# A change to a kernel

A Trainium2 kernel in raw Bass. Each change is traced through the code before it is run; then its result is given, and at the end why.

## The inputs

From the reference program:

~~~python
D_MODEL = 1024
BATCH = 1
SEQ = 1024
DEPTH = 1
DEC_BATCH = 8
DEC_SEQ = 4
PAST_LEN = 4096
PAGE_SIZE = 128
EPS = 1e-6
M_HEADS = 4
M_HD = 128
M_DIM = M_HEADS * M_HD
M_CONV = 4
M_CHUNK = 64
N_HEADS = 8
N_KV = 2
N_HPG = N_HEADS // N_KV
N_HD = 64
N_DIM = N_HEADS * N_HD
CMP_BLK = 32
SEL_BLK = 64
TOPK = 16
WINDOW = 512
SEL_QBLK = 64
WIN_QBLK = 128
FORCE_SCORE = 1e4
NB = 32
MAX_DIST = 1024
MEM_LEN = 256
X_HEADS = 4
X_HD = D_MODEL // X_HEADS
D_FF = 2816
F_CONV = 3
IN_SIZES = (M_DIM, M_DIM, M_HEADS, M_HEADS, M_DIM, N_DIM, 2 * N_KV * N_HD, 2 * N_KV * N_HD, 2 * N_KV * N_HD, 3 * N_HEADS, D_MODEL, D_MODEL)
IN_DIM = 3 * M_DIM + 2 * M_HEADS + N_DIM + 6 * N_KV * N_HD + 3 * N_HEADS + 2 * D_MODEL
kernel_name = 'hybrid_mlstm_nsa_decoder_step'
~~~

The reference program's inputs, by name, type and shape:

~~~text
x_prompt: float32 [1, 1024, 1024]
x_sample: float32 [8, 4, 1024]
mem_prompt: float32 [1, 256, 1024]
cache_nsa_kv: float32 [1, 320, 128, 4, 2, 64]
cache_win_kv: float32 [1, 8, 512, 2, 2, 64]
state_mlstm_C: float32 [1, 8, 4, 128, 128]
state_mlstm_n: float32 [1, 8, 4, 128]
state_mlstm_m: float32 [1, 8, 4]
state_mlstm_conv: float32 [1, 8, 3, 512]
state_ffn_conv: float32 [1, 8, 2, 2816]
cache_mem_kv: float32 [1, 8, 256, 2, 4, 256]
page_table: int32 [8, 32]
rel_bias: float32 [32, 8]
norms: float32 [1, 6, 1024]
w_in: float32 [1, 1024, 4896]
m_gate_b: float32 [1, 2, 4]
m_conv_w: float32 [1, 4, 512]
m_conv_b: float32 [1, 512]
m_wq: float32 [1, 4, 128, 128]
m_wk: float32 [1, 4, 128, 128]
m_norm: float32 [1, 4, 128]
cmp_w1: float32 [1, 2, 2048, 64]
cmp_w2: float32 [1, 2, 64, 64]
cmp_pe: float32 [1, 2, 32, 64]
w_up_m: float32 [1, 512, 1024]
w_up_n: float32 [1, 512, 1024]
w_out: float32 [1, 1024, 1024]
x_wq: float32 [1, 1024, 1024]
x_wkv: float32 [1, 1024, 2048]
x_wo: float32 [1, 1024, 1024]
f_wu: float32 [1, 1024, 2816]
f_wg: float32 [1, 1024, 2816]
f_wd: float32 [1, 2816, 1024]
f_conv_w: float32 [1, 3, 2816]
f_conv_b: float32 [1, 2816]
~~~

## The kernel

This version passes the check below. Parts that the changes do not touch are left out, as marked.

~~~python
from contextlib import ExitStack, contextmanager
import concourse.bass as bass
import numpy as np
from concourse import mybir
F32 = mybir.dt.float32
I32 = mybir.dt.int32
F32R = mybir.dt.float32r
ACT = mybir.ActivationFunctionType
ALU = mybir.AluOpType
AX = mybir.AxisListType
ds = bass.ds
P = 128
D = 1024
KD = D // P
TP = 1024
NTILE = TP // P
NSEQ, TS = 8, 4
NS = NSEQ * TS
T = TP + NS
# ... lines 20 to 23 left out
NH, HD = 8, 64
NPAIR = NH // 2
# ... lines 26 to 30 left out
NPAGE = PAST // PAGE
NBUCKET, MAX_DIST = 32, 1024
MEM = 256
# ... lines 34 to 39 left out
N_VSEL, N_VWIN, N_IG, N_FG, N_GN, N_END = 0, 128, 256, 260, 264, 288
TOKW = 1312
Q_KCMP, Q_KSEL, Q_KWIN = 8, 10, 11
NFEAT = 12
def high_part(nc, high, x):
    return nc.vector.tensor_copy(high, x)
def low_part(engine, low, x, high):
    return engine.tensor_tensor(low, x, high.bitcast(F32), ALU.subtract)
# ... lines 48 to 56 left out
        ins = nc.tensor.matmul(out, w[a], x[b], start=first and n == 0, stop=last and n == 2)
# ... lines 58 to 76 left out
    last = [n for n in numbers if n + 1 not in numbers]
# ... lines 78 to 96 left out
def front(nc, A, K, consts, gains, pages, x, high, low, wlow, extra, ring, tokm, tokn, zm, zn, zhalf, hm, cw, gb, sm, psum):
# ... lines 98 to 111 left out
    with stage(nc, "front") as (ctx, sem):
# ... lines 113 to 121 left out
        S = {m: sem(m) for m in names}
# ... lines 123 to 332 left out
        def _(ve):
# ... lines 334 to 374 left out
            gates, conv = Chain(ve, S["gate_steps"]), Chain(ve, S["conv_steps"])
# ... lines 376 to 409 left out
def mlstm(nc, A, O, K, N, zm, hm, cw, wqk, tokm, tokn, sm, pages, psum):
# ... lines 411 to 413 left out
    with stage(nc, "mlstm") as (ctx, sem):
# ... lines 415 to 435 left out
        S = {n: sem(n) for n in names}
# ... lines 437 to 452 left out
        def _(sp):
# ... lines 454 to 458 left out
            sp.dma_start(O["s_mconv"], xs[:, :, :, TS:TS + 3]).then_inc(S["stored"], 16)
            sp.wait_ge(S["conv_kept"], 16)
            sp.dma_start(N["C"][:, :, :, :], A["s_C0"]).then_inc(N["C_ahead"], 16)
            first_sequence(sp, range(0, NPAGE, 2), N["kv_ahead"])
            sp.wait_ge(S["finished"], 3)
            sp.dma_start(O["p_C"], Ct[:, :, :]).then_inc(S["stored"], 16)
            sp.dma_start(O["p_n"], cn[:, :]).then_inc(S["stored"], 16)
            sp.dma_start(O["p_m"], mc[0:1, NTILE, :]).then_inc(S["stored"], 16)
# ... lines 467 to 562 left out
            nc.tensor.matmul(psum[:, GATE, 320:320 + R], K["last"][:, :], m1[:, :], start=True, stop=True)
            nc.tensor.matmul(psum[:, GATE, 320 + R:320 + 2 * R], K["last"][:, :], b[:, 0:NTILE, :].rearrange("p t h -> p (t h)"),
                             start=True, stop=True).then_inc(S["last_ready"], 1)
# ... lines 566 to 593 left out
        def _(act):
# ... lines 595 to 631 left out
            for i in range(NTILE):
# ... lines 633 to 635 left out
                if i + 3 == NTILE:
                    act.wait_ge(S["conv_ready"], 1)
                    nc.scalar.activation(hm[:, :, TP:T], hm[:, :, TP:T], ACT.Silu).then_inc(S["silu_done"], 1)
            act.wait_ge(S["square_ready"], 1)
            nc.scalar.activation(fac[:, :], fac[:, :], ACT.Sqrt).then_inc(S["root_ready"], 1)
            for i in range(NTILE):
                act.wait_ge(S["turned"], i + 1)
                nc.scalar.activation(hm[:, :, i * P:(i + 1) * P], row4(i % 2), ACT.Copy).then_inc(S["h_stored"], 1)
        @block.vector
        def _(ve):
            ch, conv, run, tail = (Chain(ve, S[k]) for k in ("steps", "conv_steps", "run_steps", "tail"))
            def convolve_sample():
                for c in range(4):
                    nc.vector.tensor_copy(xs[:, c, :, 3:3 + TS], zm[:, c, TP:T].rearrange("p (b t) -> p b t", t=TS)).then_inc(S["staged"], 1)
# ... lines 650 to 659 left out
                nc.vector.tensor_copy(hm[:, :, TP:T].rearrange("p c (b t) -> p c b t", t=TS), ys[:, :, :, :]).then_inc(S["conv_ready"], 1)
# ... lines 661 to 758 left out
STRIPW, CSTRIPW, WSTRIPW = TP, NCMP + 4 * (NTILE - 1), WIN + P
# ... lines 760 to 770 left out
def states_and_blocks(nc, A, O, K, N, zn, hm, tokm, sm, pages, ring, tile_at, spare, psum):
    NB = PAST // CB
    with stage(nc, "sab") as (ctx, sem):
# ... lines 774 to 782 left out
        place, limit = spare
# ... lines 784 to 790 left out
        w2, pb = dead("w2", [P, 2, P]), dead("pb", [P, 8])
# ... lines 792 to 814 left out
        S = {n: sem(n) for n in names}
# ... lines 816 to 818 left out
        last = NTILE
# ... lines 820 to 837 left out
        def turn_pairs(copy, kv):
            for g in range(2):
                for odd in range(2):
                    copy(pairs[odd * HD:(odd + 1) * HD, kv, g, 0:NPR],
                         zn[g * HD:(g + 1) * HD, Q_KCMP - 4 + kv, odd:TP:2]).then_inc(S["turned_pairs"], 1)
        @block.sync
        def _(sp):
# ... lines 845 to 854 left out
            for g in range(2):
                sp.dma_start(ring[:, g, :], bias_source(A, NPAIR * g)).then_inc(S["strip_loaded"], 16)
# ... lines 857 to 860 left out
            sp.dma_start(O["s_C"], C[:, :, :, :]).then_inc(S["stored"], 16)
            sp.wait_ge(S["norm_ready"], 1)
            sp.dma_start(O["s_n"], n8[:, :, :]).then_inc(S["stored"], 16)
            sp.dma_start(O["s_m"], sl8[:, MH:2 * MH]).then_inc(S["stored"], 16)
# ... lines 865 to 870 left out
        def _(pe):
# ... lines 872 to 890 left out
            def own_first(kv):
                if kv == 0:
                    pe.wait_ge(N["w1_ahead"], 16)
# ... lines 894 to 905 left out
            def first(n, kv):
                if kv == 0 and n == 0:
                    pe.wait_ge(N["kv_ahead"], 16 * NPAGE // 2)
                    pe.wait_ge(N["kv_ahead_soft"], 16 * NPAGE // 2)
# ... lines 910 to 927 left out
            def scores():
# ... lines 929 to 931 left out
                mm.then_inc(S["scores_ready"], 1)
# ... lines 933 to 935 left out
            def from_state(heads):
                pe.wait_ge(N["C_ahead"], 16)
# ... lines 938 to 1061 left out
        def _(ve):
# ... lines 1063 to 1066 left out
            def blocks(n):
                ve.wait_ge(S["layer2_ready"], n + 1)
                nc.vector.tensor_copy(N["kc"][:, n, :], psum[:, 2, 0:NB])
                nc.vector.tensor_copy(N["vc"][:, n, :], psum[:, 2, P:2 * P]).then_inc(S["copied"], 1)
# ... lines 1071 to 1106 left out
            nc.vector.tensor_copy(pb[:, 0:2], psum[:, 0:2, NCMP]).then_inc(S["bias_ready"], 1)
            ve.wait_ge(S["scores_ready"], 1)
# ... lines 1109 to 1119 left out
            nc.vector.tensor_copy(N["vcmp"], psum[:, 2, P:2 * P]).then_inc(S["copied"], 1)
# ... lines 1121 to 1159 left out
    last = list(x.ap[-1])
# ... lines 1161 to 1163 left out
CMPC, TAILC = 1024, 1152
BW = TAILC + NS
# ... lines 1166 to 1168 left out
def sparse_items():
# ... lines 1170 to 1172 left out
    after = dict(zip(gaps, own))
    after[2, 0], after[3, NTILE - 1] = (CLOSE, 0, 0), (CLOSE, 1, 0)
    items = []
    for p in range(NPAIR):
        items += [(CMP, p, 0)]
        for t in range(NTILE):
            items += [(SEL, p, t), (SLIDE, p, t)]
# ... lines 1180 to 1186 stand in the diff
    NBUF = 3
    FIRST, REST = slice(0, 2), slice(2, None)
    CH = 4 * PAGE
    LASTC = CHUNKS - 1
    NBLK = PAST // SB
    CMPK, WINK, NK = CHUNKS, CHUNKS + 1, CHUNKS + 2
    chunk_items = [u for u in range(U) if items[u][0] == PAGES]
    chunk_of = {u: m for m, u in enumerate(chunk_items)}
    has_tail = lambda u: items[u][0] == PAGES and items[u][2] in (WINDOW, LASTC)
    def keys(u):
        br, p, t = items[u]
        first = 0 if br == SEL else max(0, t - WIN // P)
        return first, (t + 1 - first) * P
    def widths(u):
        br = items[u][0]
# ... lines 1202 to 1208 stand in the diff
            return []
        if br in (CMP, OWN_BLOCKS):
            return [2]
        if br == PAGES:
            return [2, 0] if has_tail(u) else [2]
# ... lines 1214 to 1219 stand in the diff
    softmaxed = [u for u in range(U) if items[u][0] in (CMP, SEL, SLIDE, PAGES, OWN_BLOCKS)]
    nth = {u: n for n, u in enumerate(softmaxed)}
    scaled = [u for u in range(U) if items[u][0] in (CMP, SEL, SLIDE)]
    scaled_nth = {u: n for n, u in enumerate(scaled)}
    tiled = [u for u in range(U) if items[u][0] in (SEL, SLIDE, PAGES)]
    order = {u: n for n, u in enumerate(tiled)}
    between = [u for u in range(U) if items[u][0] in (OWN_BLOCKS, PAGES, CLOSE)]
# ... lines 1227 to 1232 stand in the diff
        strip = lambda p: strip1[:, :, :] if p % 2 else ring[:, :, :]
        wstrip, cstrip = sb("wstrip", [P, 2, 2, WSTRIPW]), sb("cstrip", [P, 2, 2, CSTRIPW])
        pb = sb("p", [P, NBUF, 2, TP])
        pt = sb("pt", [P, 2, NTILE, 2, P])
        pc, pct = sb("pc", [P, 2, NTILE, NCMP]), sb("pct", [P, 4, P])
        cm, cs, cg = sb("cm", [P, 2, NTILE]), sb("cs", [P, 2, NTILE]), sb("cg", [P, 2, NPAIR, NTILE])
        nm, sums, rs = sb("nm", [P, NBUF, 2, 2]), sb("sums", [P, NBUF, 2]), sb("rs", [P, NBUF, 2])
        kv1 = sb("kv1", [P, 4, 2 * CH])
        kv1_at = nc.sbuf_base - 4 * 4 * 2 * CH
        kv = (tile_at("na_kv0", [P, 4, 2 * CH], hm_at), kv1)
        onehot = tile_at("na_onehot", [P, BW], kv1_at)
# ... lines 1244 to 1246 left out
        bias = tile_at("na_bias", [P, BW], cmp_at)
        spc = tile_at("na_spc", [P, 2, P], cmp_at + 4 * BW)
        spt = tile_at("na_spt", [P, 4, P], cmp_at + 4 * (BW + 2 * P))
        row_token = tile_at("na_row_token", [NS, 2, P], kv1_at + 4 * BW)
        qf = sb("qf", [P, 2, P])
        far, tails, tailb, kept4 = sb("far", [P, 2, NBLK]), sb("tails", [P, 4, NS]), sb("tailb", [P, 2, NS]), sb("kept4", [P, TS])
        imp, top, bmask = sb("imp", [P, 2, NBLK + 1]), sb("top", [P, 2, 16]), sb("bmask", [P, 2, NBLK + 1])
        scm, scs = sb("scm", [P, 2]), sb("scs", [P, 2])
        snm, first_nm, ssums = sb("snm", [P, 2, NK]), sb("first_nm", [P, 1]), sb("ssums", [P, 2, NK])
        wt, fac, least, tot = sb("wt", [P, 2, NK]), sb("fac", [P, 2, NK]), sb("least", [P, 2]), sb("tot", [P, 2])
        pv, wpv, acc = sb("pv", [P, CHUNKS, P]), sb("wpv", [P, 4, P]), sb("acc", [P, P])
# ... lines 1258 to 1265 stand in the diff
        block = ctx.enter_context(nc.Block())
        logits_done = lambda u: pieces_of[u][-1] + 1
        SP_PAGES, POOL_PAGES = [(b, p) for b in (0, 1) for p in range(4)], [(b, p) for b in (2, 3) for p in range(4)]
        chunk = lambda m: items[chunk_items[m]]
        hard = lambda m: 16 * (4 if chunk(m)[2] == WINDOW else len(SP_PAGES))
        soft = lambda m: 16 * (0 if chunk(m)[2] == WINDOW else len(POOL_PAGES))
        filled = lambda m, size: sum(size(j) for j in range(m % 2, m + 1, 2))
        def slot_free(eng, m):
# ... lines 1274 to 1277 left out
            else:
                eng.wait_ge(S["scores_ready"], logits_done(at[OWN_BIAS, 0, 0]))
        def load(eng, m, mine, done):
            _, s, c = chunk(m)
            page = [eng.value_load(pages[0:1, i:i + 1], min_val=0, max_val=N["n_pool"] - 1)
# ... lines 1283 to 1288 left out
        def _(sp):
# ... lines 1290 to 1297 left out
            def load_strip(p):
                for g in range(2):
                    sp.dma_start(strip(p)[:, g, :], bias_source(A, p + NPAIR * g)).then_inc(strip_loaded[p % 2], 16)
# ... lines 1301 to 1304 left out
            sp.dma_start(A["hm_spill"], hm).then_inc(S["hm_kept"], 16)
            sp.dma_start(O["zkv"], zn[:, 4:8, :]).then_inc(S["zkv_kept"], 16)
            sp.dma_start(O["winp"], A["winp"]).then_inc(S["kept"], 16)
            sp.dma_start(O["tkv"], tokn[:, :, 0:2 * P]).then_inc(S["kept"], 16)
            load_chunk(0)
            load_strip(1)
            for u in range(U):
# ... lines 1312 to 1314 left out
                if br == CMP and p:
                    sp.wait_ge(S["logits_ready"], logits_done(at[SLIDE, p - 1, NTILE - 1]))
                    if p + 1 < NPAIR:
                        load_strip(p + 1)
                    else:
                        sp.dma_start(first_merge_unit(ring), A["w_merge"][0][:, 0:MERGE_UNIT]).then_inc(S["ahead_loaded"], 16)
                if br == PAGES:
# ... lines 1322 to 1324 left out
                    elif m % 2 == 0:
                        slot_free(sp, m)
                        sp.dma_start(hm, A["hm_spill"]).then_inc(S["hm_back"], 16)
            sp.wait_ge(S["hm_back"], 16)
            sp.wait_ge(S["ahead_loaded"], 16)
            sp.wait_ge(S["zkv_kept"], 16)
            sp.wait_ge(S["kept"], 32)
        @block.gpsimd
        def _(pool):
            def other_strips(p):
# ... lines 1335 to 1337 left out
                nc.gpsimd.tensor_copy(wstrip[:, p % 2, :, P:WSTRIPW], backwards(strip(p)[:, :, 0:WIN]))
                nc.gpsimd.tensor_tensor(wstrip[:, p % 2, :, 0:P], backwards(strip(p)[:, :, WIN:WSTRIPW]),
                                        K["wmask"].unsqueeze(1).to_broadcast([P, 2, P]), ALU.add).then_inc(S["wstrip_ready"], 1)
            nc.gpsimd.memset(cstrip[:, :, :, NCMP:CSTRIPW], NEG).then_inc(S["cstrip_ready"], 1)
            other_strips(0)
            for t in range(NTILE):
                nc.gpsimd.tensor_copy(cg[:, :, :, NTILE - 1 - t].rearrange("p g i -> p (g i)"),
                                      gates[:, t, CMP:3 * NH:3]).then_inc(S["gates_ready"], 1)
# ... lines 1346 to 1352 stand in the diff
                if br == PAGES and chunk_of[u] + 2 < len(chunk_items):
                    load(pool, chunk_of[u] + 2, POOL_PAGES, kv_soft)
        @block.tensor
        def _(pe):
            def page_keys(m, b):
                x = kv[m % 2][:, b, :]
# ... lines 1359 to 1362 left out
            def scores(u):
# ... lines 1364 to 1374 left out
                for n in pieces_of[u]:
# ... lines 1376 to 1379 left out
                    if br == OWN_BIAS:
# ... lines 1381 to 1389 left out
                        last.then_inc(S["scores_ready"], 1)
                        continue
                    if br == OWN_BLOCKS:
                        for s in range(2):
                            for b in range(4):
                                r = slice(b * 32, (b + 1) * 32)
                                nc.tensor.matmul(psum[r, bank, s * P:(s + 1) * P], qf[:, s, r], N["kc"][:, 4 * s + b, :], start=True, stop=True)
                        for k, feature in enumerate((Q_KWIN, Q_KSEL)):
                            for s in range(2):
                                last = nc.tensor.matmul(psum[:, bank + 1, (2 * k + s) * NS:(2 * k + s + 1) * NS], qf[:, s, :],
                                                        zn[:, feature - 4, TP:T], start=True, stop=True)
                        last.then_inc(S["scores_ready"], 1)
                        continue
                    if br == PAGES:
                        for b in range(4):
                            r = slice(b * 32, (b + 1) * 32)
# ... lines 1406 to 1411 stand in the diff
                            out = psum[:, bank + g, 0:w]
                            if br == CMP:
                                t = NTILE - 1 - j
# ... lines 1415 to 1421 stand in the diff
                    last.then_inc(S["scores_ready"], 1)
            def turn(u, some):
                br, p, t = items[u]
                if br in (OWN_BIAS, CLOSE):
                    return
                if some == FIRST:
# ... lines 1428 to 1460 left out
            def between_tiles(u):
# ... lines 1462 to 1466 left out
                if br == CLOSE:
                    pe.wait_ge(S["acc_ready"], s + 1)
# ... lines 1469 to 1492 left out
            def values(u):
# ... lines 1494 to 1498 left out
                k0, nk = keys(u)
                if br == SEL:
# ... lines 1501 to 1506 left out
                    pe.wait_ge(S["copied"], turns_of[at[CMP, p, 0]][-1] + 1)
# ... lines 1508 to 1529 left out
        def _(act):
            def exp(u):
# ... lines 1532 to 1539 left out
                act.wait_ge(S["logits_ready"], logits_done(u))
# ... lines 1541 to 1546 left out
                if br == PAGES:
# ... lines 1548 to 1551 left out
                    if t == LASTC:
                        act.wait_ge(S["least_ready"], p + 1)
                        nc.scalar.activation(wt[:, p, 0:CHUNKS], snm[:, p, 0:CHUNKS], ACT.Exp, bias=least[:, p:p + 1], scale=-1.0
                                             ).then_inc(S["weight_ready"], 1)
# ... lines 1556 to 1561 left out
            def copies(u, some):
                br, p, t = items[u]
                if some == FIRST:
                    if br in (SEL, SLIDE, PAGES) and order[u] >= 2:
                        act.wait_ge(S["pv_ready"], order[u] - 1)
                    if br == CMP and p:
                        act.wait_ge(S["pv_ready"], order[at[SEL, p - 1, NTILE - 1]] + 1)
# ... lines 1569 to 1587 left out
        def _(ve):
            ch = Chain(ve, S["steps"])
            def negated(out, x, plus, start, least_out):
                return nc.vector.tensor_tensor_reduce(out=out, in0=x, in1=plus, scale=-1.0, scalar=start, op0=ALU.add, op1=ALU.min,
                                                      accum_out=least_out)
            def block_logits(u):
# ... lines 1594 to 1596 left out
                if p:
                    ve.wait_ge(S["turn_ready"], turns_of[at[CMP, p - 1, 0]][-1] + 1)
                ve.wait_ge(S["cstrip_ready"], p + 2)
                ve.wait_ge(S["scores_ready"], n + 1)
# ... lines 1601 to 1607 left out
            def own_bias(u):
                n = pieces_of[u][0]
                bank = 2 * (n % 2)
                ve.wait_ge(S["zkv_kept"], 16)
                ve.wait_ge(S["scores_ready"], n + 1)
# ... lines 1613 to 1615 left out
                ve.wait_ge(S["scores_ready"], n + 1)
# ... lines 1617 to 1626 left out
            def own_logits(u):
                n = pieces_of[u][0]
                bank = 2 * (n % 2)
                ve.wait_ge(S["scores_ready"], n + 1)
# ... lines 1631 to 1633 left out
            def page_logits(u):
# ... lines 1635 to 1641 left out
                ve.wait_ge(S["scores_ready"], n + 1)
# ... lines 1643 to 1661 left out
            def logits(u):
# ... lines 1663 to 1665 left out
                if br in (PAGES, SEL, SLIDE) and order[u] >= NBUF:
                    ve.wait_ge(S["turn_ready"], turns_of[tiled[order[u] - NBUF]][-1] + 1)
                if br in (CMP, OWN_BIAS, OWN_BLOCKS, PAGES):
                    return {CMP: block_logits, OWN_BIAS: own_bias, OWN_BLOCKS: own_logits, PAGES: page_logits}[br](u)
                b = order[u] % NBUF
                if t == 0 and br == SEL and p:
                    ve.wait_ge(strip_loaded[p % 2], 32 * ((p + 1) // 2))
                if br == SLIDE and t == WIN // P:
                    ve.wait_ge(S["wstrip_ready"], p + 1)
                for n in pieces_of[u]:
                    _, i, w = pieces[n]
                    ve.wait_ge(S["scores_ready"], n + 1)
                    if i:
# ... lines 1679 to 1689 stand in the diff
                p = items[u][1]
                ve.wait_ge(S["exp_ready"], nth[u] + 1)
                nc.vector.tensor_reduce(cs[:, :, :], pc[:, :, :, :], AX.X, ALU.add).then_inc(S["cmp_steps"], 1)
                ve.wait_ge(S["cmp_steps"], 5 * p + 3)
                nc.vector.reciprocal(cs[:, :, :], cs[:, :, :]).then_inc(S["cmp_steps"], 1)
                ve.wait_ge(S["gates_ready"], NTILE + 1)
# ... lines 1696 to 1700 left out
            def factors(u):
# ... lines 1702 to 1704 left out
                if br == CMP:
# ... lines 1706 to 1735 left out
            def sum_factors(s):
                ve.wait_ge(S["weight_ready"], s + 1)
# ... lines 1738 to 1745 left out
            def add_values(s):
# ... lines 1747 to 1750 left out
                nc.vector.scalar_tensor_tensor(out=acc[:, :], in0=wpv[:, 2 + s, :], scalar=fac[:, s, WINK:WINK + 1], in1=acc[:, :],
                                               op0=ALU.mult, op1=ALU.add).then_inc(S["acc_ready"], 1)
# ... lines 1753 to 1808 left out
def merge(nc, A, h, high, low, hm, on, x_half, gated, dst_high, dst_low, over, ring, acc):
# ... lines 1810 to 1812 left out
    with stage(nc, "merge") as (ctx, sem):
# ... lines 1814 to 1821 left out
        S = {n: sem(n) for n in names}
# ... lines 1823 to 1827 left out
        def _(sp):
# ... lines 1829 to 1832 left out
            for u, (r, i) in enumerate(units):
# ... lines 1834 to 1843 left out
                if u == n_chunks:
                    for j in range(2):
                        sp.dma_start(ring[:, j, :], A["w_out"][j]).then_inc(S["ahead_loaded"], 16)
            sp.wait_ge(S["ahead_loaded"], 32)
        @block.gpsimd
        def _(pool):
            pool.wait_ge(S["w_high"], 1)
            for c in (slice(GATE, UNIT), slice(0, GATE)):
                low_part(nc.gpsimd, w_lo[:, 0, c], first_merge_unit(ring)[:, c], w_hi[:, 0, c]).then_inc(S["w_low"], 1)
            for u in range(1, len(units)):
                pool.wait_ge(S["w_high"], u + 1)
                low_part(nc.gpsimd, w_lo[:, u % 2, :], w[:, u % 2, :], w_hi[:, u % 2, :]).then_inc(S["w_low"], 1)
        @block.tensor
        def _(pe):
            def gates(u):
# ... lines 1859 to 1892 left out
        def _(act):
            for g in range(NG):
                c = slice(g * GW, (g + 1) * GW)
                nc.scalar.activation(b_high[0][:, :, c], hm[:, :, c], ACT.Copy).then_inc(S["b_high"], 1)
# ... lines 1897 to 1903 left out
            for u, (r, i) in enumerate(units):
                if u == n_chunks:
                    act.wait_ge(S["branch_ready"], u)
                    for k in range(4):
                        nc.scalar.activation(b_high[1][:, k, :], on[:, k, :], ACT.Copy).then_inc(S["b_high"], 1)
# ... lines 1909 to 1918 left out
        def _(ve):
# ... lines 1920 to 1925 left out
            for g in range(NG):
                c = slice(g * GW, (g + 1) * GW)
                ve.wait_ge(S["b_high"], g + 1)
                low_part(nc.vector, b_low[0][:, :, c], hm[:, :, c], b_high[0][:, :, c]).then_inc(S["b_low"], 1)
            for g in range(NG):
                low_columns(nc, ve, low, h, high, slice(g * GW, (g + 1) * GW), KD, g, S["x_high"], S["x_low"])
            for u, (r, i) in enumerate(units):
                if u == n_chunks:
                    for k in range(4):
                        ve.wait_ge(S["b_high"], NG + k + 1)
                        low_part(nc.vector, b_low[1][:, k, :], on[:, k, :], b_high[1][:, k, :]).then_inc(S["b_low"], 1)
# ... lines 1937 to 1940 left out
                if r:
# ... lines 1942 to 1944 left out
                    low_part(nc.vector, dst_low[:, i, :], gate, dst_high[:, i, :]).then_inc(S["parts"], 1)
                if u + 2 < len(units):
                    split_weights(u + 2)
def out_and_query(nc, A, K, gains, high, low, y, x, x_low, qx, half, mem, mem_halves, key_high, key_low, ring, psum):
# ... lines 1949 to 1952 left out
    at = {v: i for i, v in enumerate(order)}
# ... lines 1954 to 1957 left out
    with stage(nc, "oq") as (ctx, sem):
# ... lines 1959 to 1967 left out
        S = {m: sem(m) for m in names}
# ... lines 1969 to 1971 left out
        bank = lambda i: psum[:, i % 6, 0:GW]
# ... lines 1973 to 1977 left out
        def wait_drained(eng, i):
# ... lines 1979 to 1983 left out
            else:
                eng.wait_ge(S["queries_stored"], sum(1 for v, _ in order[:i + 1] if v >= KD))
# ... lines 1986 to 1988 left out
        def _(sp):
# ... lines 1990 to 1995 left out
            for u in range(2, NU):
                load_unit(u)
                if u == KD:
                    sp.dma_start(mem[:, :, :], A["mem"]).then_inc(S["ahead_loaded"], 16)
            for u in range(2):
                wait_w_low(sp, NU - 2 + u)
                sp.dma_start(ring[:, u, :], A["x_wk"][u]).then_inc(S["ahead_loaded"], 16)
            sp.wait_ge(S["ahead_loaded"], 48)
# ... lines 2004 to 2069 left out
        def _(act):
# ... lines 2071 to 2076 left out
            def drain(u, g):
                n = sum(1 for v, _ in order[:at[(u, g)]] if v < KD)
                act.wait_ge(S["steps_done"], a_step(u, g))
                nc.scalar.activation(y[:, u, col(g)], bank(at[(u, g)]), ACT.Copy, scale=gains[:, 1, u:u + 1]).then_inc(S["y_copied"], 1)
                if u == 0:
                    nc.scalar.activation(acc[:, g, :], bank(at[(u, g)]), ACT.Square).then_inc(S["sq_ready"], 1)
                else:
# ... lines 2084 to 2086 left out
                    nc.scalar.activation(sq[:, m % 2, :], bank(at[(u, g)]), ACT.Square).then_inc(S["sq_ready"], 1)
# ... lines 2088 to 2145 left out
            act.wait_ge(S["ahead_loaded"], 48)
# ... lines 2147 to 2149 left out
            for u in range(2):
                nc.scalar.activation(key_high[:, u, :], ring[:, u, :], ACT.Copy).then_inc(S["ahead_high"], 1)
        @block.gpsimd
        def _(pool):
            def weights_low(u):
                pool.wait_ge(S["w_high"], u + 1)
                low_part(nc.gpsimd, half[:, u % 4, 1, :], ring[:, u % 2, :], half[:, u % 4, 0, :]).then_inc(S["w_low_pool"], 1)
# ... lines 2157 to 2159 left out
            low_part(nc.gpsimd, mem_halves[1][:, :, :], mem[:, :, :], mem_halves[0][:, :, :]).then_inc(S["ahead_low"], 1)
            for u in range(2):
                pool.wait_ge(S["ahead_high"], u + 2)
                low_part(nc.gpsimd, key_low[:, u, :], ring[:, u, :], key_high[:, u, :]).then_inc(S["ahead_low"], 1)
        @block.vector
        def _(ve):
            def weights_low(u):
                ve.wait_ge(S["w_high"], u + 1)
                low_part(nc.vector, half[:, u % 4, 1, :], ring[:, u % 2, :], half[:, u % 4, 0, :]).then_inc(S["w_low"], 1)
# ... lines 2169 to 2215 left out
            def drain(u, g):
                ve.wait_ge(S["steps_done"], at[(u, g)] + 1)
                ve.wait_ge(S["row_copied"], g + 1)
                nc.vector.tensor_tensor(qx[:, u - KD, col(g)], bank(at[(u, g)]), row[:, g, :], ALU.mult).then_inc(S["queries_stored"], 1)
# ... lines 2220 to 2278 left out
def memory_keys_values(nc, A, mem, mk, mv, ring_low, key_high, wk, wk_low, wv, wv_low, wv_high, kv, psum):
# ... lines 2280 to 2282 left out
    with stage(nc, "memory") as (ctx, sem):
        names = ("key_ready", "key_kept", "value_ready", "value_kept", "own_loaded", "key_high", "key_low", "wv_high", "wv_low")
        S = {n: sem(n) for n in names}
# ... lines 2286 to 2299 left out
        def _(pe):
            for u in range(KD):
                if u >= 2:
                    pe.wait_ge(S["key_low"], u - 1)
# ... lines 2304 to 2321 left out
        def _(act):
            for u in range(2, KD):
                act.wait_ge(wk_loaded[load_of[u]], 16)
                act.wait_ge(S["key_ready"], u - 1)
                nc.scalar.activation(key_high[:, u % 2, :], wk[:, u - 2, :], ACT.Copy).then_inc(S["key_high"], 1)
# ... lines 2327 to 2332 left out
        def _(ve):
# ... lines 2334 to 2336 left out
            def value_lows(j):
                for k in range(KD):
                    ve.wait_ge(S["wv_high"], KD * j + k + 1)
                    low_part(nc.vector, wv_low[:, j, k, :], wv[:, j, k, :], wv_high[:, KD * j + k, :]).then_inc(S["wv_low"], 1)
# ... lines 2341 to 2344 left out
            for u in range(2, KD):
                ve.wait_ge(S["key_high"], u - 1)
                low_part(nc.vector, wk_low[:, u - 2, :], wk[:, u - 2, :], key_high[:, u % 2, :]).then_inc(S["key_low"], 1)
# ... lines 2348 to 2354 left out
def cross(nc, A, O, K, qx, mk, mv, kv, qz, vo, ox, ring, psum):
    units = [(i, h) for i in range(NTILE) for h in range(XH)]
    U = len(units)
    DC = KD // XH
    NRING, NPB = 4, 3
    KEYS_AT, VALUES_AT, OUT_AT = (4, 12), (20, 28), (23, U - 1)
    with stage(nc, "x") as (ctx, sem):
# ... lines 2362 to 2369 left out
        S = {n: sem(n) for n in names}
# ... lines 2371 to 2373 left out
        def _(sp):
            for n in range(2):
                sp.dma_start(kv[:, n, :], A["mem_k"][n]).then_inc(S["first_loaded"], 16)
            for u in range(2):
                sp.dma_start(ring[:, u, :], A["x_wo"][u]).then_inc(S["ahead_loaded"], 16)
            sp.dma_start(O["mk"], mk[:, :, :]).then_inc(S["stored"], 16)
            sp.dma_start(O["mv"], mv[:, :, :]).then_inc(S["stored"], 16)
            for n in range(NRING, 2 * NSEQ):
                at = (n - NRING) // 4
                if at < 2:
                    sp.wait_ge(S["k_used"], at + 1)
                else:
                    sp.wait_ge(S["s_value_ready"], 2 * (at - 1))
                src = A["mem_k"][n] if n < NSEQ else A["mem_v"][n - NSEQ]
                sp.dma_start(kv[:, n % NRING, :], src).then_inc(loaded[n % NRING], 16)
            sp.wait_ge(S["ahead_loaded"], 32)
# ... lines 2390 to 2503 left out
        def _(ve):
# ... lines 2505 to 2520 left out
            def place(a, half):
# ... lines 2522 to 2560 left out
def feed_forward(nc, A, O, K, gains, ox, high, low, x, y, mid, mid_low, small, extra, spare, ring, tile_at, psum):
# ... lines 2562 to 2570 left out
    at = {v: i for i, v in enumerate(order)}
# ... lines 2572 to 2586 left out
    with stage(nc, "ff") as (ctx, sem):
# ... lines 2588 to 2592 left out
        def place(name, shape):
# ... lines 2594 to 2616 left out
        S = {m: sem(m) for m in names}
# ... lines 2618 to 2620 left out
        bank = lambda v: psum[:, at[v] % 6, 0:GW]
# ... lines 2622 to 2626 left out
        def wait_step(eng, u, g):
            eng.wait_ge(S["steps_done"], at[(u, g)] + 1)
# ... lines 2629 to 2638 left out
        def _(sp):
# ... lines 2640 to 2654 left out
            sp.dma_start(O["p_fconv"], pstate[:, :, :]).then_inc(S["stored"], 16)
            sp.dma_start(O["s_fconv"], state[:, :, :, :]).then_inc(S["stored"], 16)
# ... lines 2657 to 2662 left out
            for g in range(NG):
                for j, p in enumerate(pairs):
                    sp.wait_ge(S["summed3"], 4 * g + j + 1)
                    c = slice(2 * p, 2 * p + 2)
                    sp.dma_start(O["y"][:, c, col(g)], x[:, c, col(g)]).then_inc(S["stored"], 16)
# ... lines 2668 to 2755 left out
        def _(act):
            def input_high(g):
                for k in range(KD):
                    nc.scalar.activation(high[:, k, col(g)], ox[:, k, col(g)], ACT.Copy).then_inc(S["in_high"], 1)
# ... lines 2760 to 2792 left out
            def halves(g, j):
# ... lines 2794 to 2796 left out
                for c in (2 * p, 2 * p + 1):
                    nc.scalar.activation(high[:, c, col(g)], x[:, c, col(g)], ACT.Copy, scale=gains[:, 4, c:c + 1]).then_inc(S["high_ready"], 1)
# ... lines 2799 to 2918 left out
        def _(pool):
            def weights_low(u):
                pool.wait_ge(S["w_high"], u + 1)
                n = depth(u) * P
                low_part(nc.gpsimd, half(u)[:, 1, 0:n], ring[:, u % 2, 0:n], half(u)[:, 0, 0:n]).then_inc(S["w_low"], 1)
# ... lines 2924 to 2926 left out
        def _(ve):
            ch = Chain(ve, S["steps"])
            def weights_low(u):
                ve.wait_ge(S["w_high"], u + 1)
                low_part(nc.vector, half(u)[:, 1, :], ring[:, u % 2, :], half(u)[:, 0, :]).then_inc(S["w_low_dve"], 1)
            def input_low(g):
                for k in range(KD):
                    ve.wait_ge(S["in_high"], KD * g + k + 1)
                    low_part(nc.vector, low[:, k, col(g)], ox[:, k, col(g)], high[:, k, col(g)]).then_inc(S["in_low"], 1)
# ... lines 2936 to 2968 left out
            def lows(g, j):
                p = pairs[j]
                for c in (2 * p, 2 * p + 1):
                    ve.wait_ge(S["high_ready"], KD * g + 2 * j + c % 2 + 1)
                    nc.vector.scalar_tensor_tensor(out=low[:, c, col(g)], in0=x[:, c, col(g)], scalar=gains[:, 4, c:c + 1],
                                                   in1=high[:, c, col(g)].bitcast(F32), op0=ALU.mult, op1=ALU.subtract).then_inc(S["low_ready"], 1)
# ... lines 2975 to 2979 left out
            def convolve(i, g):
# ... lines 2981 to 2988 left out
                if g == NG - 1:
                    nc.vector.tensor_copy(us[:, :, 0:2], state[:, i, :, :])
                    nc.vector.tensor_copy(us[:, :, 2:2 + TS], u[:, TP:T].rearrange("p (b t) -> p b t", t=TS))
                    nc.vector.tensor_copy(pstate[:, i, :], u[:, TP - 2:TP]).then_inc(S["states_kept"], 1)
# ... lines 2993 to 3008 left out
                if g == NG - 1:
                    nc.vector.tensor_copy(cv[:, TP:T].rearrange("p (b t) -> p b t", t=TS), cs[:, :, :]).then_inc(S["conv_ready"], 1)
# ... lines 3011 to 3025 left out
            def first_low(g):
                for k in range(PARTS[0][1]):
                    ve.wait_ge(S["d_high0"], PARTS[0][1] * g + k + 1)
                    low_part(nc.vector, mid_low[:, k, col(g)], mid[:, k, col(g)], down_place(0, k)[:, col(g)]).then_inc(S["d_low0"], 1)
            def next_low(p, k):
                c = PARTS[p][0] + k
                ve.wait_ge(S["d_high"], c - PARTS[0][1] + 1)
                low_part(nc.vector, mid_low[:, c, :], mid[:, c, :], down_place(p, k)).then_inc(S["d_low"], 1)
# ... lines 3034 to 3178 left out
def build(nc, A, O):
    with ExitStack() as ctx:
        K, place = {}, {}
        def sb(name, shape, c=ctx):
# ... lines 3183 to 3187 left out
        psum = ctx.enter_context(nc.psum_tensor("psum", [P, 8, 512], F32))
# ... lines 3189 to 3192 left out
        ring = sb("ring", [P, 2, KD * P])
        pages = ctx.enter_context(nc.sbuf_tensor("pages", [1, NSEQ * NPAGE], I32))
        low = sb("low", [P, KD, T])
        hm, zm = low[:, 0:4, :], low[:, 4:8, :]
        x = low
        late = ctx.enter_context(ExitStack())
        zn = sb("zn", [P, NFEAT - 4, T], late)
        tokn = sb("tokn", [P, NTILE + 1, N_END], late)
        branch_gates = sb("branch_gates", [P, NTILE + 1, 3 * NH], late)
# ... lines 3202 to 3206 left out
        with ExitStack() as c:
            high = c.enter_context(nc.sbuf_tensor("h_high", [P, KD, T], F32R))
            low_h = c.enter_context(nc.sbuf_tensor("h_low", [P, KD, T], F32R))
            extra = c.enter_context(nc.sbuf_tensor("tok_half", [P, 2, 2, 512], F32R))
            front(nc, A, K, consts, gains, pages, zn, high, low_h, over("in_half", "low", [P, 8, 2, 512]), extra, ring, tokm, tokn, zm, zn, over("zn_half", "zn", [P, KD, T]), hm, cw, gb, sm, psum)
        with ExitStack() as c:
            N = {"n_pool": A["pool"].shape[0],
                 "soft": {n: ctx.enter_context(nc.semaphore(n)) for n in ("c0", "c1", "n0", "n1")}}
            N.update({n: ctx.enter_context(nc.semaphore(n)) for n in ("w1_ahead", "C_ahead", "kv_ahead", "kv_ahead_soft")})
            tile_at = lambda name, shape, at: nc.alloc_sbuf_tensor_at(name, shape, F32, offset=at)
            N.update(kv_at=nc.sbuf_base, kv=tile_at("first_pages", [P, NPAGE, 2 * PAGE], nc.sbuf_base),
                     w1=tile_at("block_w1", [P, 2, CB // 2, HD], W1_AT), C=tile_at("sample_C", [P, NSEQ, MH, MD], place["low"] + 4 * 4 * T))
            mlstm(nc, A, O, K, N, zm, hm, cw, heads_weights(ring), tokm, tokn, sm, pages, psum)
            N.update(block_views(tile_at("blocks", [P, BLOCKS_W], place["tokm"])))
            states_and_blocks(nc, A, O, K, N, zn, hm, tokm, sm, pages, ring, tile_at,
                              (place["tokm"] + 4 * BLOCKS_W, place["tokm"] + 4 * NTILE * (C_OG + 512)), psum)
        early.close()
# ... lines 3224 to 3230 stand in the diff
        h = sb("h_again", [P, KD, T])
        h_low = over("h_again_low", "h_again", [P, KD, T])
        high = ctx.enter_context(nc.sbuf_tensor("x_half_high", [P, KD, T], F32R))
        high_at = nc.sbuf_base - 4 * KD * T
        oq_half = nc.alloc_sbuf_tensor_at("oq_half", [P, 4, 2, KD * P], F32R, offset=high_at)
        TILE = 4 * KD * T
        m_at = high_at - 3 * TILE
        assert m_at == place["low"] + TILE
        qx = tile_at("qx", [P, KD, T], m_at)
        merge(nc, A, h, high, h_low, hm, zm, over("branch_half", "low", [P, KD, T]), tile_at("gated", [P, KD, T], m_at),
              m_high, m_low, lambda name, at, shape: nc.alloc_sbuf_tensor_at(name, shape, F32R, offset=at), ring, psum)
        mem = tile_at("mem", [P, KD, MEM], nc.sbuf_base + 4 * (KD * MEM + 2 * D))
        split_at = lambda name, shape, at: nc.alloc_sbuf_tensor_at(name, shape, F32R, offset=at)
        mem_halves = (split_at("mem_high", [P, KD, MEM], high_at), split_at("mem_low", [P, KD, MEM], nc.sbuf_base + 4 * (KD * MEM + 2 * D)))
        key_high = split_at("x_wk_high", [P, 2, KD * P], high_at + 4 * KD * MEM)
        ring_low = split_at("ring_low", [P, 2, KD * P], place["ring"])
        out_and_query(nc, A, K, gains, m_high, m_low, h, x, h_low, qx, oq_half, mem, mem_halves, key_high, ring_low, ring, psum)
# ... lines 3248 to 3292 left out
def lay_out(v):
# ... lines 3294 to 3299 left out
    at, parts = 0, []
# ... lines 3301 to 3374 left out
OUTS = {"y": (P, KD, T), "p_mconv": (P, 4, 3), "s_mconv": (P, 4, NSEQ, 3), "p_C": (P, MH, MD), "p_n": (P, MH),
        "p_m": (1, MH), "s_C": (P, NSEQ, MH, MD), "s_n": (NSEQ, MH, MD), "s_m": (NSEQ, MH), "winp": (NSEQ, P, 2, WIN),
        "mk": (P, KD, MEM), "mv": (P, 2, D), "p_fconv": (P, KF, 2), "s_fconv": (P, KF, NSEQ, 2), "zkv": (P, 4, T), "tkv": (P, NTILE + 1, 2 * P)}
def kernel(**inputs):
# ... lines 3379 to 3383 left out
    A = {n: nc.dram_tensor("in_" + n, a.shape, mybir.dt.from_np(a.dtype), kind="ExternalInput").ap() for n, a in L.items()}
    for n, s in SCRATCH.items():
        A[n] = nc.dram_tensor(n, s, F32, kind="Internal").ap()
    O = {n: nc.dram_tensor("out_" + n, s, F32, kind="ExternalOutput").ap() for n, s in OUTS.items()}
# ... lines 3388 to 3408 left out
~~~

## The check

Each version is built for the chip and then run in the instruction-level simulator with its race detector on. The run must end, and the outputs must be finite and agree with the reference within bounds. A version can fail by a data race, a semaphore race, a deadlock, NaN or inf, wrong values, a read of memory that it has not written, or a refusal by the build. The simulator fills memory that was never written with NaN and refuses most reads of bytes that still belong to an earlier tile.

## Change 1, to the kernel above

~~~diff
--- before.py
+++ after.py
@@ -1180,7 +1180,7 @@
             if (p, t) in after:
                 items += [after[p, t]]
     return items
-def sparse_attention(nc, A, O, K, N, zn, hm, tokn, gates, pages, on, ring, tile_at, hm_at, cmp_at, psum):
+def sparse_attention(nc, A, O, K, N, zn, zn_low, hm, tokn, gates, pages, on, ring, tile_at, split_at, hm_at, cmp_at, psum):
     items = sparse_items()
     at = {x: u for u, x in enumerate(items)}
     U = len(items)
@@ -1202,7 +1202,7 @@
         if br in (OWN_BIAS, OWN_BLOCKS, PAGES, CLOSE):
             return {OWN_BIAS: [512, 512], OWN_BLOCKS: [512], PAGES: [CH], CLOSE: []}[br]
         n = NTILE * NCMP if br == CMP else keys(u)[1]
-        return [min(512, n - c) for c in range(0, n, 512)]
+        return [384, 256] if n == 640 else [min(512, n - c) for c in range(0, n, 512)]
     def turn_sizes(u):
         br = items[u][0]
         if br in (OWN_BIAS, CLOSE):
@@ -1214,6 +1214,7 @@
         n = keys(u)[1] // P
         return [min(2, n - k) for k in range(0, n, 2)]
     pieces = [(u, i, w) for u in range(U) for i, w in enumerate(widths(u))]
+    begin = [sum(widths(u)[:i]) for u, i, _ in pieces]
     pieces_of = [[n for n, x in enumerate(pieces) if x[0] == u] for u in range(U)]
     turns = [(u, 2 * i, m) for u in range(U) for i, m in enumerate(turn_sizes(u))]
     turns_of = [[n for n, x in enumerate(turns) if x[0] == u] for u in range(U)]
@@ -1227,6 +1228,8 @@
     between_nth = {u: n for n, u in enumerate(between)}
     def tiles_before(u):
         return sum(1 for v in range(u) if items[v][0] == SLIDE)
+    split_tiles = [(p, t) for p in range(NPAIR) for t in range(1, NTILE)]
+    split_nth = {v: n for n, v in enumerate(split_tiles)}
     with stage(nc, "nsa") as (ctx, sem):
         sb = lambda n, s: ctx.enter_context(nc.sbuf_tensor("na_" + n, s, F32))
         strip1 = sb("strip1", [P, 2, STRIPW])
@@ -1258,8 +1261,11 @@
         names = ("cstrip_ready", "scores_ready", "logits_ready", "exp_ready", "inverted", "scaled", "turn_ready", "copied",
                  "pv_ready", "on_stored", "gates_ready", "wstrip_ready", "cmp_steps", "kept", "zkv_kept", "hm_kept", "hm_back",
                  "own_loaded", "rel_ready", "q_ready", "steps", "own_pc", "between_ready", "between_kept", "least_ready",
-                 "weight_ready", "acc_ready", "ahead_loaded")
+                 "weight_ready", "acc_ready", "ahead_loaded", "key_high", "key_low", "tile_high", "tile_low")
         S = {n: sem(n) for n in names}
+        keys_at = -(-nc.sbuf_base // 32) * 32
+        key_high, key_low = (split_at(f"na_key_{n}", [P, 2, TP], keys_at + j * 8 * TP) for j, n in enumerate(("high", "low")))
+        tile_high = [split_at("na_tile_high0", [P, P], keys_at + 16 * TP), split_at("na_tile_high1", [P, P], cmp_at + 4 * (BW + 6 * P))]
         kv_loaded = [sem(f"kv_loaded{j}") for j in range(2)]
         strip_loaded = [sem(f"strip_loaded{j}") for j in range(2)]
         kv_soft = [N["soft"][f"n{j}"] for j in range(2)]
@@ -1346,7 +1352,26 @@
             pool.wait_ge(S["gates_ready"], NTILE)
             nc.gpsimd.tensor_scalar(cg[:, :, :, NTILE - 1], cg[:, :, :, NTILE - 1], K["seen"][:, 0:1], None, ALU.mult
                                     ).then_inc(S["gates_ready"], 1)
-            for u in range(U):
+            for f, feature in enumerate((Q_KSEL, Q_KWIN)):
+                x = zn[:, feature - 4, 0:TP]
+                nc.gpsimd.tensor_copy(key_high[:, f, :], x).then_inc(S["key_high"], 1)
+                pool.wait_ge(S["key_high"], f + 1)
+                low_part(nc.gpsimd, key_low[:, f, :], x, key_high[:, f, :]).then_inc(S["key_low"], 1)
+            def split_tile(p, t):
+                n = split_nth[p, t]
+                q = slice(t * P, (t + 1) * P)
+                if t == 1:
+                    pool.wait_ge(S["scores_ready"], logits_done(at[CMP, p, 0]))
+                if n >= 2:
+                    pool.wait_ge(S["scores_ready"], logits_done(at[(SLIDE,) + split_tiles[n - 2]]))
+                nc.gpsimd.tensor_copy(tile_high[n % 2][:, :], zn[:, p, q]).then_inc(S["tile_high"], 1)
+                pool.wait_ge(S["tile_high"], n + 1)
+                low_part(nc.gpsimd, zn_low[:, p, q], zn[:, p, q], tile_high[n % 2][:, :]).then_inc(S["tile_low"], 1)
+            for u in range(-5, U):
+                if u + 5 < U and items[u + 5][0] == SEL and items[u + 5][2]:
+                    split_tile(*items[u + 5][1:])
+                if u < 0:
+                    continue
                 br, p, t = items[u]
                 if br == SEL and t == NTILE - 1 and p + 1 < NPAIR:
                     other_strips(p + 1)
@@ -1406,6 +1431,19 @@
                             last = nc.tensor.matmul(psum[r, bank, :], qf[:, p, r], page_keys(m, b), start=True, stop=True)
                         last.then_inc(S["scores_ready"], 1)
                         continue
+                    if br != CMP and t:
+                        f = 0 if br == SEL else 1
+                        k = slice(keys(u)[0] * P + begin[n], keys(u)[0] * P + begin[n] + w)
+                        pe.wait_ge(S["key_low"], f + 1)
+                        pe.wait_ge(S["tile_low"], split_nth[p, t] + 1)
+                        q = (tile_high[split_nth[p, t] % 2], zn_low[:, p, t * P:(t + 1) * P])
+                        for j, (a, b) in enumerate(((0, 0), (0, 1), (1, 0))):
+                            for g in range(2):
+                                hs = slice(g * HD, (g + 1) * HD)
+                                last = nc.tensor.matmul(psum[:, bank + g, 0:w], q[a][hs, :], (key_high, key_low)[b][hs, f, k],
+                                                        start=(j == 0), stop=(j == 2))
+                        last.then_inc(S["scores_ready"], 1)
+                        continue
                     for j in range(NTILE if br == CMP else 1):
                         for g in range(2):
                             hs = slice(g * HD, (g + 1) * HD)
@@ -1415,7 +1453,7 @@
                                 last = nc.tensor.matmul(out[:, j * NCMP:(j + 1) * NCMP], zn[hs, p, t * P:(t + 1) * P],
                                                         N["kcmp"][hs, :], start=True, stop=True)
                             else:
-                                k0 = keys(u)[0] * P + 512 * i
+                                k0 = keys(u)[0] * P + begin[n]
                                 src = zn[:, (Q_KSEL if br == SEL else Q_KWIN) - 4, :]
                                 last = nc.tensor.matmul(out, zn[hs, p, t * P:(t + 1) * P], src[hs, k0:k0 + w],
                                                         start=True, stop=True)
@@ -1679,11 +1717,11 @@
                         ve.wait_ge(S["logits_ready"], n)
                     for g in range(2):
                         if br == SEL or t < WIN // P:
-                            end = (t + 1) * P - 512 * i
+                            end = (t + 1) * P - begin[n]
                             plus = backwards(strip(p)[:, g, end - w:end])
                         else:
-                            plus = wstrip[:, p % 2, g, 512 * i:512 * i + w]
-                        ins = negated(pb[:, b, g, 512 * i:512 * i + w], psum[:, 2 * (n % 2) + g, 0:w], plus,
+                            plus = wstrip[:, p % 2, g, begin[n]:begin[n] + w]
+                        ins = negated(pb[:, b, g, begin[n]:begin[n] + w], psum[:, 2 * (n % 2) + g, 0:w], plus,
                                       nm[:, b, g, 0:1] if i else -NEG, nm[:, b, g, i:i + 1])
                     ins.then_inc(S["logits_ready"], 1)
             def block_factors(u):
@@ -3224,7 +3262,8 @@
         with ExitStack() as c:
             sb("blocks_kept", [P, BLOCKS_W], c)
             assert place["blocks_kept"] == place["tokm"]
-            sparse_attention(nc, A, O, K, N, zn, hm, tokn, branch_gates, pages, zm, ring, tile_at, place["low"], place["zn"] + 4 * 4 * T, psum)
+            split_at = lambda name, shape, at: nc.alloc_sbuf_tensor_at(name, shape, F32R, offset=at)
+            sparse_attention(nc, A, O, K, N, zn, split_at("zn_low", [P, NFEAT - 4, T], place["zn"]), hm, tokn, branch_gates, pages, zm, ring, tile_at, split_at, place["low"], place["zn"] + 4 * 4 * T, psum)
         late.close()
         m_low = ctx.enter_context(nc.sbuf_tensor("merged_low", [P, KD, T], F32R))
         m_high = ctx.enter_context(nc.sbuf_tensor("merged_high", [P, KD, T], F32R))
~~~

### Trace

1. Hunks in order.
   - The signature gains `zn_low` and `split_at`.
   - `widths` gives `[384, 256]` for 640, and `begin` replaces `512 * i`.
   - `split_tiles` and `split_nth` number the tiles (p, t) with t from 1.
   - Four semaphores are added: `key_high`, `key_low`, `tile_high`, `tile_low`. Buffers `key_high`, `key_low` sit at `keys_at`, slot 0 of `tile_high` behind them, slot 1 at `cmp_at + 4 * (BW + 6 * P)`.
   - Pool splits the keys, then query tiles five items ahead.
   - PE runs three F32R products for SEL and SLIDE with t > 0.
   - The plain PE path and DVE `logits` use `begin[n]`.
   - The call passes `zn_low` at `place["zn"]`.

2. Do the new widths cover the keys? For SEL t = 4, n = 640 gives starts 0 and 384, ends 384 and 640. For SLIDE t = 7, `keys` gives first = 3 and 640 keys, so PE columns start at 384 and 768 and end at 1024. SEL t = 7 keeps 512 + 512, and t = 1 has one piece of 256. The DVE `end` for the second 640 piece is 640 − 384 = 256, so `end - w` is 0. The count stays two pieces, so `nm[..., 2]` and the bank parity `2 * (n % 2)` hold. Closed by the arithmetic.

3. Are the accumulation groups sound? The order is j = 0 for g = 0, 1, then j = 1, then j = 2, on `bank + g`. Each g has its own bank, one start and one stop, and at most 512 columns. The PSUM page of the Trainium skill says `first_mm` clears only the bank that it writes, so the two open groups do not meet. The products are high·high, high·low and low·high. `last` is g = 1, j = 2; the TensorE page says matmuls finish in program order, so its increment covers both banks.

4. `zn_low` has zn's address, and Pool writes `zn_low[:, p, q]` over `zn[:, p, q]`. Who still needs the full value? CMP p reads all eight tiles of `zn[hs, p, ...]`. `split_tile` with t = 1 waits for `logits_done(at[CMP, p, 0])`, and later tiles of p follow on Pool. Tile t = 0 is never split, and its plain matmul reads `zn`. The sample reads in print use columns TP:T, and q ends at 1024. The in-place subtract reads and writes the same elements. The copy into `tile_high` reads zn first, and Pool waits on `tile_high` >= n + 1 before the subtract. Closed.

5. Is a `tile_high` slot reused too soon? For n = 2, (0, 3) waits for SLIDE (0, 1) scores, which follow SEL (0, 1). For n = 7, (1, 1) waits for SLIDE (0, 6). The last, n = 27, (3, 7), waits for (3, 5). PE scored tile n − 2 only after `tile_low` reached n − 1, so Pool's earlier read of the slot is also finished. Closed. The semaphores step by 1 from one engine, and every wait names its exact count.

6. Can Pool and PE wait on each other? Splitting SEL at v waits for SLIDE two tiles back, at v − 3 or before, which is u + 2 in Pool's iteration u. With no inserted item, SEL (p, 7) at u brings `split_tile(p + 1, 1)`, waiting for CMP scores at u + 2, ahead of `other_strips(p + 1)`. PE needs no `cstrip` for CMP scores; DVE does, in `block_logits`, after those scores. For PAGES, the load comes after the split of u + 5. PE's exact lookahead is left out; the printed waits form no cycle.

7. Where does slot 1 of `tile_high` lie? `cmp_at` is `place["zn"] + 16 * T`, the start of `zn[:, 4, :]`. BW is 1152 + 32 = 1184 words, so the slot begins at 1184 + 768 = 1952 and ends at 2080. The two feature rows hold 2112 words, so it does not enter `zn[:, 6, :]`, the selection keys. `spt` ends exactly at 1952, so these two do not overlap. In zn terms, 1952 − 1056 = 896, so the slot is `zn[:, 5, 896:1024]`.

8. Does anything still read `zn[:, 5, 896:1024]` when Pool first writes it? SP issues `sp.dma_start(O["zkv"], zn[:, 4:8, :]).then_inc(S["zkv_kept"], 16)` in this stage. That DMA reads exactly those bytes, and `zkv_kept` reaching 16 shows its completion. DVE respects that in `own_bias`: `ve.wait_ge(S["zkv_kept"], 16)` comes before the writes to that area.
   Pool's first use of slot 1 is n = 1, tile (0, 2). It is reached before or about item 0. For n = 1 neither `if` in `split_tile` waits: t is 2 and n is below 2. The previous tile (0, 1) waited only for the CMP 0 scores, and its own `tile_high`. The earlier Pool waits in print are `gates_ready` and `key_high`, both raised by Pool itself.
   No printed Pool line waits for `zkv_kept`.

9. Could the order come indirectly? The CMP 0 scores come from PE, whose printed operands are `zn[hs, p, ...]` and `N["kcmp"]`, neither tied to the store. The DVE wait is in OWN_BIAS, an item inserted after a SEL/SLIDE tile, while n = 1 depends on CMP 0 only; nothing from OWN_BIAS precedes that write. SP's own wait for `zkv_kept` is at its end. The strip load that Pool's `other_strips(0)` consumes is a separate DMA; the DMA page says DMAs are not ordered by queue or engine, only by the full completion semaphore. Some waits at the head of `scores` and in `other_strips` are left out, so a hidden one is conceivable. On the printed lines the read of `zn[:, 5]` and the Pool write stay unordered.

10. Remaining places. The key buffers take 2 × 8 KiB and slot 0 takes 512 bytes above `nc.sbuf_base`, aligned to 32; the total cannot be formed. Pool reads `zn[:, 6]` and `zn[:, 7]` while the store reads them too, which is harmless. Pool writes both keys before PE's `key_low` wait passes, so no unwritten read appears. All Pool operands are in SBUF, legal for it.

11. Forecast: the splitting arithmetic, in-place low parts, slots and PSUM groups close. The open fault is `tile_high` slot 1, written by Pool over `zn[:, 5, 896:1024]` with no order after the `zkv` store that reads it. A detector of unordered accesses would report it whatever the actual timing; if the store were late, output `zkv` would also hold query data. A data race is expected first.

Verdict before the run: it fails with a data race (chance of passing: 13 in 100).

### Result

The version failed with a data race.

~~~text
RaceCondition: Single-core race (core 0)
WRITE(na_tile_high1_7926) without proper synchronization with prior op READ(zn) that updates None to 16, but this WRITE only waited on None >= 0 since its last clear or decrement (16 increments before that are not counted). The prior op is SDMA packets on HWDGE queue of SP (qSPDynamicHW) engines 0,1,2,3,4,5,6,7,8,9,10,11,12,13,14,15 (#175 on engine 0).
Prior Instruction I-7939 :  SP DMACopy out=[dt.float32@out_zkv_set:[[4224, 128], [1, 4224]]] in=[dt.float32@zn_set+4224:[[8448, 128], [1, 4224]]] queue=qSPDynamicHW mode=Copy oob_is_err=True cce_op=AluOpType.bypass single_packet=False ant_dge_precooked=True  update:S[nsa_zkv_kept]+=16
Current Instruction I-10058 :  PL TensorCopy out=[dt.float32r@na_tile_high1_7926_set:[[128, 128], [1, 128]]] in=[dt.float32@zn_set+256:[[8448, 128], [1, 128]]]  update:S[nsa_tile_high]++1
~~~

## Trying a fix

Steps 8 and 9 found this. The message's write is Pool's copy from zn+256, tile (0, 2), n = 1, into `na_tile_high1`; its prior read is SP's zkv store from zn+4224, feature row 4. The write needs Pool to wait for `zkv_kept` at 16, the store's completion count.

~~~diff
--- before.py
+++ after.py
@@ -1365,4 +1365,6 @@
                 if n >= 2:
                     pool.wait_ge(S["scores_ready"], logits_done(at[(SLIDE,) + split_tiles[n - 2]]))
+                if n == 1:
+                    pool.wait_ge(S["zkv_kept"], 16)
                 nc.gpsimd.tensor_copy(tile_high[n % 2][:, :], zn[:, p, q]).then_inc(S["tile_high"], 1)
                 pool.wait_ge(S["tile_high"], n + 1)
~~~

The wait precedes the first write to slot 1, and Pool's order carries it to every later odd n. SP raises the semaphore once, by 16, from a store issued before its item loop, so the count fits and a cycle is unlikely. No space is added. What remains is a fault hidden so far: another tile on the slot in the left-out placements, or a deadlock between Pool's lookahead and the left-out waits of PE. Passing is more likely than not. Chance of passing: 77 in 100.

The patched version passed the check.

The pass confirms that `zkv_kept` at 16 orders the store before the first write to slot 1 and that the added wait makes no cycle; the patched version was not run on a chip. The patch cures the fault and keeps the whole change. It gives up the overlap of the store with Pool's splits from tile (0, 2) on. No other printed place needs mending.

## Why change 1 failed

The rule is on the DMA page of the Trainium skill: only the full completion increment shows that a DMA is done. Pool's write to the slot came after no wait for that count. A chip could be harmed too: a late store would put split query values into output `zkv` (not run). In the kernel before the change, the printed guard was in `own_bias`, whose DVE wait names `zkv_kept` at 16.

The trace in hindsight. The forecast was right: steps 7, 8 and 9 decided the case, and they hold on the slot's place and the missing wait. One phrase in step 8 is false: "reads exactly those bytes". The store reads `zn[:, 4:8, :]`, 4224 words a partition, of which the slot is 128. Step 8's remark that the wait in `own_bias` comes before "the writes to that area" rests on left-out lines, as does the place of OWN_BIAS in step 9. Step 10's "both keys" is too strong if it means the two features: for SEL, PE's wait passes at `key_low` 1, after the selection keys alone, which are the only keys that SEL reads. The result settles step 9's doubt: no hidden wait ordered the pair. It does not test step 6, though the patched version keeps those lines and runs to its end.

To carry over. When a change places a new buffer over part of a live tensor, work out the rows and columns it covers, list each DMA or engine that may still read or write them, and look for the order before the buffer's first write. For a DMA a wait for its full semaphore count gives that order, on the engine that first writes the buffer or on an engine whose later signal that engine waits for; another engine's wait alone does not serve it.
